# A change to a kernel

A Trainium2 kernel in raw Bass. Each change is traced through the code before it is run; then its result is given, and at the end why.

## The inputs

From the reference program:

~~~python
D_MODEL = 1024
BATCH = 1
SEQ = 512
DEPTH = 1
NSA_HEADS = 16
NSA_KV_GROUPS = 4
NSA_Q_PER_GROUP = NSA_HEADS // NSA_KV_GROUPS
NSA_HEAD_DIM = 64
CMP_BLOCK = 32
CMP_STRIDE = 16
CMP_HIDDEN = 4 * NSA_HEAD_DIM
SEL_BLOCK = 64
SEL_TOPK = 8
WINDOW = 512
Q_BLOCK = 64
SSM_D_INNER = 2 * D_MODEL
SSM_HEAD_DIM = 64
SSM_HEADS = SSM_D_INNER // SSM_HEAD_DIM
SSM_GROUPS = 4
SSM_STATE = 128
SSM_CONV = 4
SSM_CHUNK = 128
FFN_HIDDEN = 2816
FFN_CONV = 3
Q_W = NSA_HEADS * NSA_HEAD_DIM
KV_W = NSA_KV_GROUPS * NSA_HEAD_DIM
NSA_GATE_W = 3 * NSA_HEADS
SSM_BC_W = SSM_GROUPS * SSM_STATE
SSM_XBC_W = SSM_D_INNER + 2 * SSM_BC_W
IN_SIZES = (Q_W, KV_W, KV_W, KV_W, KV_W, KV_W, KV_W, NSA_GATE_W, SSM_D_INNER, SSM_XBC_W, SSM_HEADS, D_MODEL, D_MODEL)
IN_W = Q_W + 6 * KV_W + NSA_GATE_W + SSM_D_INNER + SSM_XBC_W + SSM_HEADS + 2 * D_MODEL
EPS = 1e-6
NEG_INF = -1e30
kernel_name = 'hybrid_nsa_ssd_convglu_block'
~~~

The reference program's inputs, by name, type and shape:

~~~text
x: float32 [1, 512, 1024]
norm1_w: float32 [1, 1024]
w_in: float32 [1, 1024, 9808]
nsa_q_gain: float32 [1, 64]
nsa_k_gain: float32 [1, 3, 64]
cmp_pe_k: float32 [1, 32, 64]
cmp_pe_v: float32 [1, 32, 64]
cmp_wk1: float32 [1, 2048, 256]
cmp_wk2: float32 [1, 256, 64]
cmp_wv1: float32 [1, 2048, 256]
cmp_wv2: float32 [1, 256, 64]
ssm_conv_w: float32 [1, 4, 3072]
ssm_conv_b: float32 [1, 3072]
ssm_dt_bias: float32 [1, 32]
ssm_a_log: float32 [1, 32]
ssm_d: float32 [1, 32]
ssm_norm_w: float32 [1, 2048]
w_proj_a: float32 [1, 1024, 1024]
w_proj_b: float32 [1, 2048, 1024]
w_out: float32 [1, 1024, 1024]
norm2_w: float32 [1, 1024]
ffn_w_up: float32 [1, 1024, 5632]
ffn_conv_w: float32 [1, 3, 5632]
ffn_conv_b: float32 [1, 5632]
ffn_w_down: float32 [1, 2816, 1024]
~~~

## The kernel

This version passes the check below. Parts that the changes do not touch are left out, as marked.

~~~python
from contextlib import ExitStack
import concourse.bass as bass
from concourse import mybir
F32 = mybir.dt.float32
F32R = mybir.dt.float32r
I32 = mybir.dt.int32
ALU = mybir.AluOpType
ACT = mybir.ActivationFunctionType
AX = mybir.AxisListType
ds = bass.ds
P = 128
T = 512
NT = T // P
D = 1024
KD = D // P
G = 4
R = 4
DH = 64
NH = G * R
NC = (T - 32) // 16 + 1
# ... lines 21 to 33 left out
CW, CB_, QG, KG = 0, 96, 120, 121
FW01, PEK, PEV = 0, 88, 104
FW2, FBI, N1, N2, SN = 0, 44, 88, 96, 104
PRE_BLOCKS = 13
GROUP_BLOCKS = 14
GATE_BLOCKS = 2 * KD
EARLY_GATES = 8
U_GRP = B_GRP = PRE_BLOCKS
U_GAT = B_GAT = PRE_BLOCKS + G * GROUP_BLOCKS
# ... lines 43 to 47 left out
OB, OC, OQ, OZ, OX = 0, 1, 2, 6, 10
# ... lines 49 to 53 left out
    before = [v for v in range(u) if slot_of(v) == slot_of(u)]
# ... lines 55 to 59 left out
        self.eng, self.sem, self.k = eng, sem, 0
# ... lines 61 to 65 left out
def program(nc, io, out, spill):
    with ExitStack() as ctx:
# ... lines 68 to 71 left out
        def sem(name):
            return ctx.enter_context(nc.semaphore(name))
# ... lines 74 to 84 left out
        pcol = sb("pcol", [P, 3, P])
# ... lines 86 to 158 left out
        zs = sb("zs", [P, NT, T], c=ph1)
# ... lines 160 to 169 left out
        ystage = cols_e(2, 4).rearrange("p (b t) -> p b t", b=4)
# ... lines 171 to 185 left out
        yT = [sb("yT_hi", [P, 24, T], F32R, ph2), sb("yT_lo", [P, 24, T], F32R, ph2)]
# ... lines 187 to 204 left out
        tb = [bank("t0"), bank("t1")]
        s0, s1, s2, ob = bank("s0"), bank("s1"), bank("s2"), bank("ob")
        w_loaded = [sem("w_loaded0"), sem("w_loaded1")]
        w_hi, w_lo, mm_done, g_rel = sem("w_hi"), sem("w_lo"), sem("mm_done"), sem("g_rel")
        x_loaded = [sem(f"x_loaded{i}") for i in range(NT)]
        n_loaded, pc_fill, pc_copied = sem("n_loaded"), sem("pc_fill"), sem("pc_copied")
        p_loaded, c_loaded, cst_ready, pe_added = (sem(n) for n in ("p_loaded", "c_loaded", "cst_ready", "pe_added"))
        const_ready, prow_zero = sem("const_ready"), sem("prow_zero")
        t_fill, t_rel = sem("t_fill"), sem("t_rel")
        act_seq, dve_seq, pool_seq = sem("act_seq"), sem("dve_seq"), sem("pool_seq")
        x_rstd, sumsq, xT_fill, h_hi, h_lo = (sem(n) for n in ("x_rstd", "sumsq", "xT_fill", "h_hi", "h_lo"))
        xn_ready = [sem(f"xn_ready{i}") for i in range(NT)]
        sp_in, sp_exp, sp_u, sp_ln, ea_log, adt_ready = (sem(n) for n in (
            "sp_in", "sp_exp", "sp_u", "sp_ln", "ea_log", "adt_ready"))
        hid_ready, kc_ready, gates_ready = (sem(n) for n in ("hid_ready", "kc_ready", "gates_ready"))
        r_hi, r_lo, kcs_hi = sem("r_hi"), sem("r_lo"), sem("kcs_hi")
        tokn_ready, gcopy_ready, vcg_ready = sem("tokn_ready"), sem("gcopy_ready"), sem("vcg_ready")
        v_hi, v_lo, pT_hi, pcT_hi = (sem(n) for n in ("v_hi", "v_lo", "pT_hi_done", "pcT_hi_done"))
        o_half, o_fold, hb_ready, cb_ready = sem("o_half"), sem("o_fold"), sem("hb_ready"), sem("cb_ready")
        c_fill, c_rel, tap_done, xd_ready = sem("c_fill"), sem("c_rel"), sem("tap_done"), sem("xd_ready")
# ... lines 225 to 231 stand in the diff
            "am_ready", "seg_fill", "seg_exp", "m_ready", "ymm"))
        am_lo, adt_split, qk_rooted, pcT_lo = sem("am_lo"), sem("adt_split"), sem("qk_rooted"), sem("pcT_lo")
        xdt_made, sq_summed = sem("xdt_made"), sem("sq_summed")
        xdt_ready, state_ready, yz_ready, ysq_done, yn_rstd, yn_ready = (sem(n) for n in (
            "xdt_ready", "state_ready", "yz_ready", "ysq_done", "yn_rstd", "yn_ready"))
        bar = [sem("phase1_over"), sem("phase2_over")]
        y_loaded = [sem(f"y_loaded{i}") for i in range(6)]
        yT_hi, yT_lo, xr_loaded = sem("yT_hi_done"), sem("yT_lo_done"), sem("xr_loaded")
        mrg_ready, m_hi, m_lo = sem("mrg_ready"), sem("m_hi"), sem("m_lo")
        x1T_fill, h2_hi, h2_lo, rrow_fill, rrow_ready = (sem(n) for n in (
            "x1T_fill", "h2_hi", "h2_lo", "rrow_fill", "rrow_ready"))
        x1_ready, x1_sumsq, x1_rstd, o_ready = (sem(n) for n in ("x1_ready", "x1_sumsq", "x1_rstd", "o_ready"))
# ... lines 244 to 258 stand in the diff
        x1T_banks = (s0, s1, s2, ob)
        xT_banks = (s0, s1, s2, ob, tb[1], gb[1], tb[0], s0)
        def gate_tile(s):
# ... lines 262 to 268 left out
        def x_unit(g, q):
            if q >= 4:
                return U_GRP + GROUP_BLOCKS * g + (OB, OC)[q - 4]
# ... lines 272 to 274 left out
        def rows_of(slot):
            cw, fw = io["ssm_conv_w"][0], io["ffn_conv_w"][0]
            return [((CW, cw.rearrange("w (b p) -> (w b) p", p=P), 96),
# ... lines 278 to 281 left out
                    ((N1, io["norm1_w"].rearrange("l (b p) -> (l b) p", p=P), 8),
                     (N2, io["norm2_w"].rearrange("l (b p) -> (l b) p", p=P), 8),
                     (SN, io["ssm_norm_w"].rearrange("l (b p) -> (l b) p", p=P), 16),
# ... lines 285 to 300 left out
        def _(sp):
            def load(u, parts):
                if u >= 2:
                    sp.wait_ge(w_lo, u - 1)
                for dst, src in parts:
                    sp.dma_start(dst, src).then_inc(w_loaded[u % 2], 16)
# ... lines 307 to 314 left out
            for i in range(NT):
                sp.dma_start(xt[:, i, :], x_v[:, i, :]).then_inc(x_loaded[i], 16)
            sides(0, w_in_cols(C_GATE, 48), 48, w_in_cols(C_DT, 80), 80)
            halves(1, w_in_cols(C_KC))
            sp.wait_ge(prow_zero, 1)
            for slot in range(2):
                for r0, src, n in rows_of(slot):
                    sp.dma_start(prow[r0:r0 + n, slot, :], src).then_inc(p_loaded, 16)
            for half in range(2):
                cols = slice(DH * half, DH * (half + 1))
                sp.dma_start(prow[QG:QG + 1, 0, cols], io["nsa_q_gain"]).then_inc(p_loaded, 16)
                sp.dma_start(prow[KG:KG + 3, 0, cols], io["nsa_k_gain"][0]).then_inc(p_loaded, 16)
            for q, name in enumerate(("ssm_dt_bias", "ssm_a_log")):
                sp.dma_start(drow[:, q, :], io[name].broadcast_to((P, SH))).then_inc(p_loaded, 16)
            sp.dma_start(drow[:, 2, :], io["ssm_d"].broadcast_to((P, SH))).then_inc(c_loaded, 16)
            halves(2, w_in_cols(C_KC + P))
            halves(3, w_in_cols(C_KC + 2 * P))
            def compressor(tiles, names):
                for tile, name in zip(tiles, names):
                    sp.dma_start(tile[:, :, :], io[name][0].rearrange("(k p) n -> p k n", p=P)).then_inc(c_loaded, 16)
# ... lines 335 to 343 left out
            def gate_unit(s):
                halves(s + (U_GAT - EARLY_GATES), w_in_cols(s * P + C_GA))
# ... lines 346 to 348 left out
            compressor(cw2, ("cmp_wk2", "cmp_wv2"))
            x_in(7, 0, 0)
            qkv(8, 0, 2)
# ... lines 352 to 357 stand in the diff
                halves(u0 + OC, w_in_cols(g * P + C_C))
                for b in range(4):
                    if g < G - 1:
                        qkv(u0 + OQ + b, g + 1, b)
                    else:
# ... lines 363 to 373 stand in the diff
                sp.dma_start(yT[1][:, 4 * i:4 * i + 4, :].bitcast(F32),
                             spill[4 * i:4 * i + 4].rearrange("k p t -> p k t")).then_inc(y_loaded[i], 16)
            sp.wait_ge(bar[0], 2)
# ... lines 377 to 383 stand in the diff
                    y_rows(0)
                y_rows(s - EARLY_GATES - 4)
            for m in range(KD):
# ... lines 387 to 399 left out
            sp.wait_ge(bar[1], 2)
            sp.wait_ge(mm_done, U_OUT)
            for i in range(NT):
                sp.dma_start(xres[:, i, :], x_v[:, i, :]).then_inc(xr_loaded, 16)
# ... lines 404 to 411 left out
            def store(n):
                h, i = n // NT, n % NT
                sp.wait_ge(o_ready, n + 1)
                sp.dma_start(out_v[:, i, D // 2 * h:D // 2 * (h + 1)], otile[i][:, :]).then_inc(out_done[i], 16)
# ... lines 416 to 421 left out
            for half in range(2):
                sp.wait_ge(o_ready, 2 * NT + half)
# ... lines 424 to 426 left out
            for i in range(NT):
                sp.wait_ge(out_done[i], 48 if i == NT - 1 else 32)
# ... lines 429 to 487 left out
        def _(pe):
# ... lines 489 to 491 left out
            def transposes(tau, par, pieces):
                fill(tau)
                for dst, src in pieces:
                    n = src.shape[0]
                    last = nc.tensor.transpose(dst, src, ident[0:n, 0:n])
                last.then_inc(t_fill, 1)
# ... lines 498 to 565 left out
            def block_of(u, between=None):
                gemm(u, u % 2, [(u, 8)], hT, between)
# ... lines 568 to 625 left out
            for g in range(G):
# ... lines 627 to 629 left out
                u0 = U_GRP + GROUP_BLOCKS * g
                def comp_scores(tiles):
                    pe.wait_ge(gcopy_ready, g + 1)
                    pe.wait_ge(r_lo, g * 6 + 8)
                    tau, par = T_(K_CS)
                    if tiles[0]:
                        fill(tau)
                    for i in tiles:
                        for r in range(R):
                            o = (i % 2 * R + r) * 64
                            ins = nc.tensor.matmul((tb[par] if i >= 2 else ob)[:, o:o + 64], qs[r][:, P * i:P * (i + 1)],
                                                   kcg[:, :, :].rearrange("p a c -> p (a c)"), start=True, stop=True)
                    if tiles[0]:
                        ins.then_inc(t_fill, 1)
                    else:
                        ins.then_inc(c_fill, 1)
                def scores(n):
                    r, br = n // 2, n % 2
                    for q, (bk, tiles) in enumerate(((s0, (3,)), (s1, (2,)), (s2, (1, 0)))):
                        if n:
                            pe.wait_ge(s_rel, g * SG + (3 * (n - 1) + q + 1))
                        for i in tiles:
                            o = 256 if i == 0 else 0
                            w = P * (i + 1)
                            for k in (khh[br], kll[br]):
                                ins = nc.tensor.matmul(bk[:, o:o + w], qs[r][:, P * i:P * (i + 1)], k[:, 0:w],
                                                       start=k is khh[br], stop=k is kll[br])
                        ins.then_inc(s_fill, 1)
                def weighted_values(n):
# ... lines 659 to 664 left out
                    for j in range(NT):
                        pe.wait_ge(t_rel, tau_of(g, K_UNIT[n] + min(j, 2)) + 1)
# ... lines 667 to 671 left out
                    if br:
                        pe.wait_ge(vcg_ready, g + 1)
                        pe.wait_ge(t_rel, tau_of(g, K_CMP + 1) + 1)
# ... lines 675 to 677 left out
                def first_scores():
                    pe.wait_ge(r_lo, g * 6 + 5)
                    pe.wait_ge(pc_copied, 1)
# ... lines 681 to 696 stand in the diff
                        scores(n + 1)
                    def comp_transposes():
                        pe.wait_ge(pc_ready, g + 1)
                        for q in range(2):
                            tau, par = T_(K_CMP + q)
# ... lines 702 to 704 left out
                    def p_transposes(ms):
                        pe.wait_ge(p_ready, g * 8 + (n + 1))
                        for m in ms:
                            tau, par = T_(K_UNIT[n] + m)
                            transposes(tau, par, [(tb[par][:, offT[j] - offT[m] + P * (i - j):offT[j] - offT[m] + P * (i - j + 1)],
                                                   prob[n % 2][:, off[i] + P * j:off[i] + P * (j + 1)])
                                                  for j in PIECES[m] for i in range(j, NT)])
                    at = {0: (2, 5), 7: (5, 7)}.get(n, (3, 6))
# ... lines 713 to 720 stand in the diff
                    if u in PAIRS or u - 1 in PAIRS:
                        half_pair(u, n % 2, between)
                    else:
                        block_of(u, between)
                def xz_transposes(c):
                    pe.wait_ge(xc_ready, g * 2 + 1)
                    tau, par = T_(K_XZ + c)
                    transposes(tau, par, [(tb[par][:, P * b:P * (b + 1)], xcx[:, b, P * c:P * (c + 1)])
                                          for b in range(4)])
                block_of(u0 + OX, {2: lambda: weighted_values(7), 3: lambda: xz_transposes(0), 4: lambda: xz_transposes(1),
# ... lines 731 to 742 left out
                for q in range(2):
                    tau, par = T_(K_BT + q)
# ... lines 745 to 750 left out
                def states(c):
                    tau, par = T_(K_ST + c)
                    pe.wait_ge(t_rel, tau_of(g, K_BT + 1) + 1)
# ... lines 754 to 756 left out
                block_of(u0 + OX + 1, {1: lambda: seg(0), 2: lambda: states(0), 3: lambda: seg(1), 4: lambda: states(1),
                                       6: lambda: states(2)})
                def step(k):
# ... lines 760 to 775 left out
                    if k % 2 == 1 and k < 7:
                        cc = c + 1
                        tau, par = T_(K_YO + c)
                        pe.wait_ge(state_ready, g * 3 + cc)
                        fill(tau)
                        nc.tensor.matmul(tb[par][:, :], xbc[:, 1, P * cc:P * (cc + 1)], state[:, cc - 1, :],
                                         start=True, stop=True).then_inc(t_fill, 1)
                block_of(u0 + OX + 2, {0: lambda: step(0), 2: lambda: step(1), 4: lambda: step(2), 6: lambda: step(3)})
# ... lines 784 to 792 stand in the diff
                block_of(U_GAT + b)
            for m2 in range(KD // 2):
                for j in range(2):
# ... lines 796 to 799 left out
            def wide_unit(u, rows, k0, banks, first, last, acc):
                pe.wait_ge(w_lo, u + 1)
                w, wl = wide(whi[slot_of(u)]), wide(wlo[slot_of(u)])
                for i in range(NT):
                    for kk in range(2):
                        hi, lo = (t[:, k0 + kk, P * i:P * (i + 1)] for t in rows)
# ... lines 806 to 862 left out
        def _(act):
# ... lines 864 to 871 left out
            def h_high(k):
                act.wait_ge(xT_fill, k + 1)
                nc.scalar.activation(hT[0][:, k, :], xT_banks[k][:, :], ACT.Copy,
                                     scale=pcol[:, 2, N1 + k:N1 + k + 1]).then_inc(h_hi, 1)
# ... lines 876 to 904 left out
            def stack_tokens(b):
# ... lines 906 to 908 left out
                for half in range(2):
# ... lines 910 to 912 left out
                    ins_ = nc.scalar.activation(cst[q][DH:P, gg, :], rows_[:, 1:T:2], ACT.Copy)
# ... lines 914 to 924 left out
            def first_tap(g, q):
                col = conv_col(g, q)
                act.wait_ge(g_rel, x_unit(g, q) + 1)
                nc.scalar.activation(conv_tile(q), raw_tile(q), ACT.Identity, scale=pcol[:, 0, col + 72 + CW:col + 73 + CW],
                                     bias=pcol[:, 0, col + CB_:col + CB_ + 1]).then_inc(tap_done, 1)
            def evac_tokens(u, h, keys):
# ... lines 931 to 934 left out
                if keys:
                    ins_ = nc.scalar.activation(sq_k[:, :, 2 * h:2 * h + 2, :], src[:, :, :, 0:DH], ACT.Square)
                else:
                    ins_ = nc.scalar.activation(sq[:, :, 2 * h:2 * h + 2, :], src, ACT.Square)
                ins_.then_inc(g_rel, 1)
# ... lines 940 to 945 left out
            nc.scalar.activation(spt[0][:, :, :], tb[1][:, :].rearrange("p (i n) -> p i n", i=NT)[:, :, 48:80],
                                 ACT.Copy).then_inc(t_rel, 1)
# ... lines 948 to 960 left out
            act.sem_inc(t_rel, 1)
            evac_x(0, 0)
            t_wait(3)
            nc.scalar.activation(hid[:, :, 0:NW], tb[1][:, :].rearrange("p (q n) -> p q n", q=4)[:, :, 0:NW],
                                 ACT.Copy).then_inc(t_rel, 1)
            t_wait(4)
            nc.scalar.activation(kv_c[:, :, :, :].rearrange("p q g d -> p (q g d)"), tb[0][0:NC, :], ACT.Copy).then_inc(t_rel, 1)
# ... lines 968 to 970 left out
            nc.scalar.activation(dec[:, :, :, :].rearrange("p q i h -> p (q i h)"), tb[1][:, 0:384], ACT.Exp).then_inc(t_rel, 1)
# ... lines 972 to 974 left out
            nc.scalar.activation(kcT[:, :, 0:NC], tb[0][:, 0:P].rearrange("p (g c) -> p g c", g=G)[:, :, 0:NC], ACT.Copy,
                                 scale=pcol[:, 0, KG:KG + 1]).then_inc(t_rel, 1)
            act.wait_ge(t_rel, TP)
            nc.scalar.activation(kcs[:, 0, :, :], kcT[:, :, :], ACT.Copy).then_inc(kcs_hi, 1)
# ... lines 979 to 985 stand in the diff
                                         scale=slopes[:, g * R + r:g * R + r + 1]).then_inc(cb_ready, 1)
            def spill_to(kt, src, stored):
                act.dma_start(spill[ds(kt, 1)].rearrange("a p t -> p (a t)"), src).then_inc(stored, 16)
            def y_square(g, c):
                act.wait_ge(yz_ready, g * 4 + (c + 1))
                if c:
                    act.wait_ge(ysq_done, g * 4 + c)
                nc.scalar.activation(junk[:, :], zs[:, c, :], ACT.Square, accum_out=stat[:, c:c + 1]).then_inc(ysq_done, 1)
            def y_scale(g):
# ... lines 995 to 1010 stand in the diff
            def value_high(br):
                nc.scalar.activation(vst[:, br, :, 0, :], tokq[:, 2 + br, :, DH:P], ACT.Copy).then_inc(v_hi, 1)
            for g in range(G):
                u0 = U_GRP + GROUP_BLOCKS * g
                def T_(k):
                    tau = tau_of(g, k)
                    return tau, tau % 2
                def evac_gate(u, dst):
                    act.wait_ge(mm_done, u + 1)
                    nc.scalar.activation(dst, gb[u % 2][:, :], ACT.Copy).then_inc(g_rel, 1)
                    hi(u + 3)
# ... lines 1022 to 1027 stand in the diff
                def evac_mid(n):
                    if n == 0:
                        act.wait_ge(v_lo, g * 2 + 2)
                    if n >= 4:
                        evac_z(n)
                    elif g < G - 1:
                        evac_tokens(u0 + OQ + n, n % 2, n >= 2)
                    else:
                        evac_gate(u0 + OQ + n, gate_tile(n))
                def evac_late(q):
                    if g < G - 1:
                        evac_x(g + 1, q)
                    else:
                        act.wait_ge(conv_done, G * 6)
                        evac_gate(u0 + OX + q, gate_tile(4 + q))
                def heads_high(e, g=g):
                    gain = HEADS[e][1]
                    tau = tau_of(g, K_BACK + e)
                    par = tau % 2
                    t_wait(tau)
                    if e in (1, 2):
                        nc.scalar.activation(khh[e - 1][:, :], tb[par][:, :], ACT.Copy,
                                             scale=pcol[:, 0, gain:gain + 1]).then_inc(r_hi, 1)
                    else:
                        r = 0 if e == 0 else 2
                        for rows in (slice(0, DH), slice(DH, P)):
                            nc.scalar.activation(qs[r + rows.start // DH][rows, :], tb[par][rows, :], ACT.Copy,
                                                 scale=pcol[rows, 0, gain:gain + 1]).then_inc(r_hi, 1)
# ... lines 1056 to 1072 left out
                def out_half(r):
# ... lines 1074 to 1077 left out
                    nc.scalar.activation(obuf[r // 2][to:to + DH, :], ob[fr:fr + DH, :], ACT.Copy).then_inc(o_half, 1)
                def o_out(pair):
                    act.wait_ge(o_fold, g * R + (2 * pair + 2))
                    spill_to(g * 2 + pair, obuf[pair][:, :], o_stored[pair])
                def exps(n, tiles=(3, 2, 1, 0)):
                    for i in tiles:
                        act.wait_ge(s_rel, g * SG + (3 * n + {3: 0, 2: 1, 1: 2, 0: 2}[i] + 1))
                        o, w = off[i], P * (i + 1)
                        nc.scalar.activation(prob[n % 2][:, o:o + w], sneg[n % 2][:, o:o + w], ACT.Exp, scale=-1.0,
                                             bias=negmx[n % 2][:, i:i + 1],
                                             accum_out=rsum[n % 2][:, i:i + 1]).then_inc(p_exp, 1)
                def am_low(k):
# ... lines 1090 to 1093 left out
                    for h in range(4):
                        e = g * SE + 4 * (k % 2) + h
                        ins_ = nc.scalar.activation(amask_lo[k % 2][:, h, :], tri_le[:, :], ACT.Copy,
                                                    scale=adtr[:, 1, k // 2, e:e + 1].bitcast(F32))
                    ins_.then_inc(am_lo, 1)
# ... lines 1099 to 1105 stand in the diff
                        act.wait_ge(conv_done, g * 6 + 4)
                        nc.scalar.activation(xcx[:, :, :], xcx[:, :, :], ACT.Silu).then_inc(xc_ready, 1)
                    if n in (2, 4, 6):
                        out_half(n // 2 - 1)
# ... lines 1110 to 1113 left out
                    for j in range(3):
                        tau, par = T_(K_UNIT[n] + j)
# ... lines 1116 to 1119 left out
                        nc.scalar.activation(pT[0][:, offT[j]:offT[j] + w], tb[par][:, 0:w], ACT.Copy).then_inc(pT_hi, 1)
# ... lines 1121 to 1127 left out
                    if n == 1:
                        for q in range(2):
                            tau, par = T_(K_CMP + q)
                            t_wait(tau)
                            for half in range(2):
                                rows = slice(DH * half, DH * (half + 1))
                                nc.scalar.activation(pcT[half][rows, 256 * q:256 * (q + 1)], tb[par][rows, 0:256],
                                                     ACT.Copy).then_inc(pcT_hi, 1)
# ... lines 1136 to 1144 left out
                act.wait_ge(g_rel, u0 + OX)
                nc.scalar.activation(zs[:, :, :], zs[:, :, :], ACT.Silu).then_inc(z_ready, 1)
# ... lines 1147 to 1151 left out
                for c in range(NT):
                    tau, par = T_(K_XZ + c)
                    t_wait(tau)
                    if c == 2:
                        t_wait(tau_of(g, K_XZ + 3))
                    nc.scalar.activation(xd[c], tb[par][:, :], ACT.Copy).then_inc(t_rel, 1)
# ... lines 1158 to 1160 left out
                act.wait_ge(t_rel, tau_of(g, K_BT))
                for q in range(2):
                    tau, par = T_(K_BT + q)
                    t_wait(tau)
                    nc.scalar.activation(Bt[:, 2 * q:2 * q + 2, :].rearrange("p c n -> p (c n)"), tb[par][:, 0:256],
                                         ACT.Copy).then_inc(t_rel, 1)
                def seg_e(k):
                    act.wait_ge(seg_fill, g * 8 + (k + 1))
                    if k >= 2:
                        act.wait_ge(ymm, g * 8 + (k - 1))
                    nc.scalar.activation(Ldec[k % 2][:, :, :].rearrange("p h n -> p (h n)"), (s1, s2)[k % 2][:, :],
# ... lines 1172 to 1178 stand in the diff
                    tau, par = T_(K_ST + c)
                    t_wait(tau)
                    dst = state[:, 0, :] if c == 0 else stc[:, c - 1, :]
                    nc.scalar.activation(dst, tb[par][:, :], ACT.Copy).then_inc(t_rel, 1)
# ... lines 1183 to 1196 left out
                        y_square(g, (k - 3) // 2)
                    if k == 5:
                        evac_late(2)
# ... lines 1200 to 1207 stand in the diff
            act.wait_ge(bar[0], 2)
            act.wait_ge(mm_done, U_GAT + 2)
            act.wait_ge(g_rel, B_GAT + 2)
            for s in range(EARLY_GATES + 2, GATE_BLOCKS):
                u = U_GAT - EARLY_GATES + s
# ... lines 1213 to 1216 left out
                if s - EARLY_GATES in early:
                    part = early[s - EARLY_GATES]
                    nc.scalar.activation(part, part, ACT.Sigmoid).then_inc(gates_ready, 1)
# ... lines 1220 to 1227 stand in the diff
                    u = U_MRG + 3 * m
                    act.wait_ge(mm_done, u + 1)
                    act.wait_ge(mrg_ready, m * 2 + 2)
                    nc.scalar.activation(pj[:, 0, :], gb[B_MRG % 2][:, :], ACT.Copy).then_inc(g_rel, 1)
# ... lines 1232 to 1236 left out
                    nc.scalar.activation(pj[:, 1, :], gb[(B_MRG + 1) % 2][:, :], ACT.Copy).then_inc(g_rel, 1)
                    hi(u + 5)
                    act.wait_ge(mrg_ready, m * 2 + 4)
                    nc.scalar.activation(mT[0][:, ds(m, 1), :].rearrange("p a t -> p (a t)"), hstage[j][:, :],
                                         ACT.Copy).then_inc(m_hi, 1)
# ... lines 1242 to 1251 left out
            def h2_high(k):
                act.wait_ge(x1T_fill, k + 1)
                nc.scalar.activation(h2T[0][:, k, :], x1T_banks[k % 4][:, :], ACT.Copy,
                                     scale=pcol[:, 2, N2 + k:N2 + k + 1]).then_inc(h2_hi, 1)
# ... lines 1256 to 1275 left out
            nc.scalar.activation(rrow[:, :], tb[0][:, :], ACT.Copy).then_inc(rrow_ready, 1)
# ... lines 1277 to 1293 left out
        def _(dve):
            seq = Count(dve, dve_seq)
            V = nc.vector
            def rsqrt(dst, src, n, scale, last=None):
# ... lines 1298 to 1304 left out
                for it in range(3):
# ... lines 1306 to 1311 left out
                    ins_ = V.scalar_tensor_tensor(out_, a, 1.5, y, ALU.add, ALU.mult)
# ... lines 1313 to 1354 left out
            def conv(g, q):
# ... lines 1356 to 1359 left out
                for s in range(1, 4):
                    if s > 1:
                        seq.fence()
                    ins_ = V.scalar_tensor_tensor(y_[:, s:T], x_[:, 0:T - s], w[3 - s], y_[:, s:T], ALU.mult, ALU.add)
# ... lines 1364 to 1454 left out
            def value_consts(g):
                for r in range(R):
                    seq.done(V.tensor_copy(vcg[g % 2][32 * r:32 * r + NC, r, :, :], vc_all[:, g, :, :].bitcast(F32)))
                    low = 32 * ((r + 2) % R)
                    ins_ = V.tensor_copy(vcg[g % 2][low:low + NC, r, 0, :], vc_all[:, g, 0, :].bitcast(F32))
# ... lines 1460 to 1478 left out
            for g in range(G):
                u0 = U_GRP + GROUP_BLOCKS * g
                def T_(k):
                    return tau_of(g, k)
                def rel(k):
                    dve.wait_ge(t_rel, T_(k) + 1)
# ... lines 1485 to 1508 left out
                def ttr(n):
                    r = n // 2
                    dve.wait_ge(hb_ready, g * R + r + 1)
                    for q, (bk, tiles) in enumerate(((s0, (3,)), (s1, (2,)), (s2, (1, 0)))):
                        dve.wait_ge(s_fill, g * SG + (3 * n + q + 1))
                        for i in tiles:
                            o, w = 256 if i == 0 else 0, P * (i + 1)
                            ins_ = V.tensor_tensor_reduce(sneg[n % 2][:, off[i]:off[i] + w], bk[:, o:o + w],
                                                          hbias[r % 2][:, P * (3 - i):T], -1.0, 3e38, ALU.add, ALU.min,
                                                          negmx[n % 2][:, i:i + 1])
                        ins_.then_inc(s_rel, 1)
# ... lines 1520 to 1525 left out
                for half in range(2):
                    if half:
                        dve.wait_ge(t_fill, T_(K_CS) + 1)
                    part = (ob, tb[T_(K_CS) % 2])[half][:, :].rearrange("p (n a c) -> p n a c", a=2, c=32)
                    rows = slice(8 * half, 8 * half + 8)
                    seq.done(V.tensor_tensor(cs3[:, rows, :], part[:, :, 0, 0:NC], cb3[:, rows, :], ALU.add))
                    seq.fence()
                    V.tensor_tensor(cs3[:, rows, :], part[:, :, 1, 0:NC], cs3[:, rows, :],
                                    ALU.add).then_inc((c_rel, t_rel)[half], 1)
                lo(u0 + 2)
                lo(u0 + 3)
                def comp_exponents():
# ... lines 1538 to 1541 left out
                    V.tensor_tensor(cs3, cs3, cstat[:, 0, :].unsqueeze(2).broadcast_to((P, NT * R, NC)),
                                    ALU.subtract).then_inc(c_sub, 1)
# ... lines 1544 to 1558 left out
                def scale(n):
# ... lines 1560 to 1564 left out
                    seq.fence()
                    for i in range(NT):
                        pr = prob[n % 2][:, off[i]:off[i] + P * (i + 1)]
                        ins_ = V.tensor_scalar(pr, pr, pscale[n % 2][:, i:i + 1], None, ALU.mult)
# ... lines 1569 to 1578 stand in the diff
                                        pT[0][:, offT[j]:offT[j] + w].bitcast(F32), ALU.subtract).then_inc(t_rel, 1)
                def cmp_low():
                    for q in range(2):
                        dve.wait_ge(pcT_hi, g * 4 + (2 * q + 2))
                        cols = slice(256 * q, 256 * (q + 1))
                        for half in range(2):
                            rows, other = (slice(DH * h, DH * (h + 1)) for h in (half, 1 - half))
                            V.tensor_tensor(pcT[half][other, cols], tb[T_(K_CMP + q) % 2][rows, 0:256],
                                            pcT[half][rows, cols].bitcast(F32), ALU.subtract).then_inc(pcT_lo, 1)
                        dve.wait_ge(pcT_lo, g * 4 + (2 * q + 2))
                        dve.sem_inc(t_rel, 1)
# ... lines 1590 to 1597 left out
                for n in range(8):
                    scale(n)
# ... lines 1600 to 1611 left out
                    if n == 5 and g < G - 1:
                        dve.wait_ge(g_rel, u0 + OQ + 4)
# ... lines 1614 to 1619 left out
                    if n == 7 and g < G - 1:
                        dve.wait_ge(g_rel, u0 + OQ + 2)
# ... lines 1622 to 1642 left out
                def combine(c):
# ... lines 1644 to 1650 left out
                    V.tensor_tensor(zs[:, c, :], xd[c], zs[:, c, :], ALU.mult).then_inc(yz_ready, 1)
                def from_state(c):
                    dve.wait_ge(t_fill, T_(K_YO + c - 1) + 1)
                    if c > 1:
                        dve.wait_ge(yz_ready, g * 4 + c)
                    V.tensor_tensor(heads(yoff[:, :]), heads(tb[T_(K_YO + c - 1) % 2][:, :]),
                                    bc(dec[:, 0, c, ds(g * SE, SE)]), ALU.mult).then_inc(t_rel, 1)
# ... lines 1658 to 1666 left out
                for k in range(6):
# ... lines 1668 to 1670 left out
                    if k < 3:
# ... lines 1672 to 1674 left out
                        else:
                            seq.done(V.tensor_tensor(heads(state[:, k, :]), heads(state[:, k - 1, :]),
                                                     bc(dec[:, 2, k, ds(g * SE, SE)]), ALU.mult))
# ... lines 1678 to 1680 left out
                    if k == 3:
                        lo(u0 + 13)
# ... lines 1683 to 1689 left out
                lo(u0 + 14)
# ... lines 1691 to 1695 left out
            lo(U_GAT + 1)
            lo(U_GAT + 2)
            lo(U_GAT + 3)
            dve.drain().then_inc(bar[0], 1)
            dve.wait_ge(bar[0], 2)
            dve.wait_ge(mm_done, U_GAT + 2)
            dve.sem_inc(mrg_ready, 2)
            for s in range(EARLY_GATES + 2, GATE_BLOCKS):
                lo(U_GAT - EARLY_GATES + s + 2)
# ... lines 1705 to 1710 stand in the diff
            dve.wait_ge(yT_hi, 6)
            part = yT[1][:, 20:24, :]
            V.tensor_tensor(part, part.bitcast(F32), yT[0][:, 20:24, :].bitcast(F32), ALU.subtract).then_inc(yT_lo, 1)
            dve.wait_ge(gates_ready, 2)
            for m2 in range(KD // 2):
                if m2 == 2:
                    dve.wait_ge(gates_ready, 3)
                for j in range(2):
                    m = m2 * 2 + j
                    def one(t, k):
                        return t[:, ds(k, 1), :].rearrange("p a t -> p (a t)")
# ... lines 1722 to 1731 left out
                    V.tensor_tensor(one(mT[1], m), hstage[j][:, :], one(mT[0], m).bitcast(F32), ALU.subtract).then_inc(m_lo, 1)
# ... lines 1733 to 1736 left out
            def h2_rest(k):
                dve.wait_ge(h2_hi, k + 1)
                V.scalar_tensor_tensor(h2T[1][:, k, :], x1T_banks[k % 4][:, :], pcol[:, 2, N2 + k:N2 + k + 1],
                                       h2T[0][:, k, :].bitcast(F32), ALU.mult, ALU.subtract).then_inc(h2_lo, 1)
# ... lines 1741 to 1827 left out
def kernel(**inputs):
# ... lines 1829 to 1838 left out
    spill = nc.dram_tensor("spill", (24, P, T), F32, kind="Internal").ap()
# ... lines 1840 to 1842 left out
~~~

## The check

Each version is built for the chip and then run in the instruction-level simulator with its race detector on. The run must end, and the outputs must be finite and agree with the reference within bounds. A version can fail by a data race, a semaphore race, a deadlock, NaN or inf, wrong values, a read of memory that it has not written, or a refusal by the build. The simulator fills memory that was never written with NaN and refuses most reads of bytes that still belong to an earlier tile.

## Change 1, to the kernel above

~~~diff
--- before.py
+++ after.py
@@ -225,7 +225,7 @@
         s_fill, s_rel, c_sub, c_exp, pc_ready = (sem(n) for n in (
             "s_fill", "s_rel", "c_sub", "c_exp", "pc_ready"))
         p_exp, p_ready, pv_done = sem("p_exp"), sem("p_ready"), sem("pv_done")
-        y_ready, z_ready = sem("y_ready"), sem("z_ready")
+        y_ready, z_ready, y_turned = sem("y_ready"), sem("z_ready"), sem("y_turned")
         o_stored, z_stored = [sem("o_stored0"), sem("o_stored1")], sem("z_stored")
         conv_done, xc_ready = sem("conv_done"), sem("xc_ready")
         am_ready, seg_fill, seg_exp, m_ready, ymm = (sem(n) for n in (
@@ -244,15 +244,14 @@
         x1_acc, o_acc, out_done = sem("x1_acc"), sem("o_acc"), [sem(f"out_done{i}") for i in range(NT)]
         silu_u, u_conv, a_ready, a_hi, a_lo = (sem(n) for n in (
             "silu_u", "u_conv", "a_ready", "a_hi", "a_lo"))
-        TP, TG = 7, 47
+        TP, TG = 7, 43
         SG = 8 * 3 + 1
-        K_BACK, K_CS, K_Y, K_CMP, K_XZ, K_BT, K_ST, K_YO = 0, 4, 5, 15, 35, 39, 41, 44
-        K_UNIT = [9, 12, 17, 20, 23, 26, 29, 32]
+        K_BACK, K_CS, K_CMP, K_XZ, K_BT, K_ST, K_YO = 0, 4, 11, 31, 35, 37, 40
+        K_UNIT = [5, 8, 13, 16, 19, 22, 25, 28]
         PIECES = ((0,), (1,), (2, 3))
         def tau_of(g, k):
-            if g == 0:
-                return TP + k - (4 if k >= K_Y + 4 else 0)
-            return TP + g * TG - 4 + (k - K_Y if g == G else k)
+            return TP + g * TG + k
+        TURNS = {1: 2, 2: 3, 3: 0, 4: 1}
         HEADS = ((0, QG), (2, KG + 1), (3, KG + 2), (1, QG))
         CONVS = (0, 1, 2, 3, 4, 5)
         tok_banks = [(s0, s1, s2, ob), (gb[B_UP % 2], gb[(B_UP + 1) % 2], tb[0], tb[1])]
@@ -352,6 +351,12 @@
             qkv(9, 0, 3)
             for q in range(1, 4):
                 x_in(9 + q, 0, q)
+            def y_out(gy, n, c):
+                sp.wait_ge(y_turned, gy * 4 + n)
+                rows = spill[8 + 4 * gy:12 + 4 * gy].rearrange("k p t -> (k p) t").rearrange("(b i) t -> i b t", i=32)
+                for a in range(4):
+                    sp.dma_start(rows[:, :, P * c + 32 * a:P * c + 32 * (a + 1)],
+                                 ystage[32 * a:32 * (a + 1), c, :].rearrange("i (b t) -> i b t", t=32)).then_inc(z_stored, 16)
             for g in range(G):
                 u0 = U_GRP + GROUP_BLOCKS * g
                 halves(u0 + OB, w_in_cols(g * P + C_B))
@@ -363,11 +368,15 @@
                         halves(u0 + OQ + b, w_in_cols(b * P + C_GA))
                 for b in range(4):
                     halves(u0 + OZ + b, w_in_cols(g * 512 + (C_Z + P * b)))
+                    if g and b:
+                        y_out(g - 1, b, TURNS[b])
                 for q in range(4):
                     if g < G - 1:
                         x_in(u0 + OX + q, g + 1, q)
                     else:
                         halves(u0 + OX + q, w_in_cols((4 + q) * P + C_GA))
+                    if g and q == 0:
+                        y_out(g - 1, 4, TURNS[4])
             for s in range(EARLY_GATES, EARLY_GATES + 5):
                 gate_unit(s)
             def y_rows(i):
@@ -377,7 +386,7 @@
             sp.wait_ge(mm_done, U_GAT + 2)
             for i in range(2):
                 sp.wait_ge(o_stored[i], 16 * (G + 1))
-            sp.wait_ge(z_stored, 64 * (G + 1))
+            sp.wait_ge(z_stored, 256 * (G - 1) + 128)
             for s in range(EARLY_GATES + 5, GATE_BLOCKS):
                 gate_unit(s)
                 if s == EARLY_GATES + 5:
@@ -681,16 +690,8 @@
                     if g:
                         pe.wait_ge(yz_ready, g * 4)
                     scores(0)
-                def y_transposes(gy, bs):
-                    pe.wait_ge(yn_ready, gy * 4 + 4)
-                    for b in bs:
-                        tau = tau_of(gy + 1, K_Y + b)
-                        transposes(tau, tau % 2, [(tb[tau % 2][:, P * c:P * (c + 1)], zs[:, c, P * b:P * (b + 1)])
-                                                  for c in range(NT)])
                 block_of(u0 + OB, {2: lambda: backs(2, g), 4: lambda: backs(3, g), 6: first_scores})
-                late_y = {6: lambda: y_transposes(g - 1, (0, 1)), 7: lambda: y_transposes(g - 1, (2,))} if g else {}
-                block_of(u0 + OC, {1: lambda: comp_scores((0, 1)), 3: lambda: comp_scores((2, 3)), 5: lambda: scores(1),
-                                   **late_y})
+                block_of(u0 + OC, {1: lambda: comp_scores((0, 1)), 3: lambda: comp_scores((2, 3)), 5: lambda: scores(1)})
                 for n in range(8):
                     r, br = n // 2, n % 2
                     if 0 < n < 7:
@@ -713,8 +714,6 @@
                     between = {at[0]: lambda: p_transposes((0, 1)), at[1]: lambda: p_transposes((2,))}
                     if n:
                         between[1] = lambda: weighted_values(n - 1)
-                    elif g:
-                        between[0] = lambda: y_transposes(g - 1, (3,))
                     if n == 1:
                         between[7] = comp_transposes
                     u = u0 + OQ + n
@@ -784,9 +783,15 @@
                 ahead = {3: lambda: backs(0, g + 1), 7: lambda: backs(1, g + 1)} if g < G - 1 else {}
                 block_of(u0 + OX + 3, {0: lambda: step(4), 2: lambda: step(5), 4: lambda: step(6), 6: lambda: step(7),
                                        **ahead})
-            block_of(U_GAT, {7: lambda: y_transposes(G - 1, (0,))})
-            block_of(U_GAT + 1, {0: lambda: y_transposes(G - 1, (1,)), 1: lambda: y_transposes(G - 1, (2,)),
-                                 2: lambda: y_transposes(G - 1, (3,))})
+            def y_transposes(bs):
+                pe.wait_ge(yn_ready, G * 4)
+                for b in bs:
+                    tau = tau_of(G, b)
+                    transposes(tau, tau % 2, [(tb[tau % 2][:, P * c:P * (c + 1)], zs[:, c, P * b:P * (b + 1)])
+                                              for c in range(NT)])
+            block_of(U_GAT, {7: lambda: y_transposes((0,))})
+            block_of(U_GAT + 1, {0: lambda: y_transposes((1,)), 1: lambda: y_transposes((2,)),
+                                 2: lambda: y_transposes((3,))})
             ya = [y[:, 0:8, :] for y in yT]
             yb_ = [y[:, 8:24, :] for y in yT]
             for b in range(2, GATE_BLOCKS - EARLY_GATES):
@@ -979,7 +984,6 @@
             act.wait_ge(t_fill, TP)
             act.sem_inc(o_stored[0], 16)
             act.sem_inc(o_stored[1], 16)
-            act.sem_inc(z_stored, 64)
             def comp_bias(g):
                 for r in range(R):
                     nc.scalar.activation(cbias[:, :, r, :], negdist_c[:, :, :], ACT.Copy,
@@ -995,16 +999,15 @@
                 act.wait_ge(yn_rstd, g + 1)
                 for c in range(2):
                     nc.scalar.activation(zs[:, c, :], zs[:, c, :], ACT.Copy, scale=rstd[:, c:c + 1]).then_inc(yn_ready, 1)
-            def y_back_out(g):
-                act.wait_ge(t_rel, tau_of(g + 1, K_Y))
+            def y_back_out():
                 for b in range(4):
-                    tau = tau_of(g + 1, K_Y + b)
+                    tau = tau_of(G, b)
                     t_wait(tau)
                     nc.scalar.activation(ystage[:, b, :], tb[tau % 2][:, :], ACT.Copy,
-                                         scale=pcol[:, 2, ds(g * 4 + (SN + b), 1)]).then_inc(y_ready, 1)
-                    act.wait_ge(y_ready, g * 4 + (b + 1))
+                                         scale=pcol[:, 2, ds((G - 1) * 4 + (SN + b), 1)]).then_inc(y_ready, 1)
+                    act.wait_ge(y_ready, b + 1)
                     act.sem_inc(t_rel, 1)
-                    spill_to(g * 4 + (8 + b), ystage[:, b, :], z_stored)
+                    spill_to((G - 1) * 4 + (8 + b), ystage[:, b, :], z_stored)
             def head_bias(g, r):
                 nc.scalar.activation(hbias[r % 2][:, :], negdist[:, :], ACT.Copy,
                                      scale=slopes[:, g * R + r:g * R + r + 1]).then_inc(hb_ready, 1)
@@ -1022,6 +1025,8 @@
                 def evac_z(n):
                     u, h, half = u0 + OQ + n, n % 2, n // 2 - 2
                     act.wait_ge(mm_done, u + 1)
+                    if g:
+                        act.wait_ge(y_turned, g * 4)
                     nc.scalar.activation(zs[:, 2 * h:2 * h + 2, 256 * half:256 * (half + 1)],
                                          gb[u % 2][:, :].rearrange("p (i n) -> p i n", i=2), ACT.Copy).then_inc(g_rel, 1)
                     hi(u + 3)
@@ -1099,7 +1104,6 @@
                 exps(0)
                 if g:
                     y_scale(g - 1)
-                    y_back_out(g - 1)
                 cs3 = cs[:, :, :, :].rearrange("p i r c -> p (i r) c")[:, :, 0:NC]
                 for n in range(8):
                     if n == 7:
@@ -1172,7 +1176,8 @@
                                          ACT.Exp).then_inc(seg_exp, 1)
                 am_low(1)
                 seg_e(0)
-                act.wait_ge(z_stored, 64 * (g + 1))
+                if g:
+                    act.wait_ge(z_stored, 256 * g)
                 for c in range(3):
                     if c == 1:
                         seg_e(1)
@@ -1200,8 +1205,8 @@
             y_square(G - 1, 3)
             evac_late(3)
             y_scale(G - 1)
-            act.wait_ge(z_stored, 64 * G)
-            y_back_out(G - 1)
+            act.wait_ge(z_stored, 256 * (G - 1))
+            y_back_out()
             for b in range(2):
                 evac_gate(U_GAT + b, gate_tile(EARLY_GATES + b))
             act.drain().then_inc(bar[0], 1)
@@ -1220,8 +1225,14 @@
                 if s < EARLY_GATES + 8:
                     i = s - EARLY_GATES - 2
                     act.wait_ge(y_loaded[i], 16)
-                    nc.scalar.activation(yT[0][:, 4 * i:4 * i + 4, :], yT[1][:, 4 * i:4 * i + 4, :].bitcast(F32),
-                                         ACT.Copy).then_inc(yT_hi, 1)
+                    if 2 <= i < 5:
+                        for k in range(4 * i, 4 * i + 4):
+                            ins_ = nc.scalar.activation(yT[0][:, k, :], yT[1][:, k, :].bitcast(F32), ACT.Copy,
+                                                        scale=pcol[:, 2, SN - 8 + k:SN - 7 + k])
+                    else:
+                        ins_ = nc.scalar.activation(yT[0][:, 4 * i:4 * i + 4, :], yT[1][:, 4 * i:4 * i + 4, :].bitcast(F32),
+                                                    ACT.Copy)
+                    ins_.then_inc(yT_hi, 1)
             for m2 in range(KD // 2):
                 for j in range(2):
                     m = m2 * 2 + j
@@ -1569,10 +1580,15 @@
                         if i < NT - 1:
                             seq.done(ins_)
                     ins_.then_inc(p_ready, 1)
+                def y_turn(n):
+                    c = TURNS[n]
+                    if n == 1:
+                        dve.wait_ge(yn_ready, g * 4)
+                    V.transpose(ystage[:, c, :], zs[:, c, :]).then_inc(y_turned, 1)
                 def p_low(n, js=range(3)):
-                    if n == 0 and g:
-                        rel(K_UNIT[0] - 1)
                     for j in js:
+                        if g and n in TURNS and j == 2:
+                            y_turn(n)
                         dve.wait_ge(pT_hi, g * 24 + (3 * n + j + 1))
                         w = piece_w[j]
                         V.tensor_tensor(pT[1][:, offT[j]:offT[j] + w], tb[T_(K_UNIT[n] + j) % 2][:, 0:w],
@@ -1705,6 +1721,13 @@
                 if s > EARLY_GATES + 2:
                     i = s - EARLY_GATES - 3
                     dve.wait_ge(yT_hi, i + 1)
+                    if 2 <= i < 5:
+                        for k in range(4 * i, 4 * i + 4):
+                            ins_ = V.scalar_tensor_tensor(yT[1][:, k, :], yT[1][:, k, :].bitcast(F32),
+                                                          pcol[:, 2, SN - 8 + k:SN - 7 + k],
+                                                          yT[0][:, k, :].bitcast(F32), ALU.mult, ALU.subtract)
+                        ins_.then_inc(yT_lo, 1)
+                        continue
                     part = yT[1][:, 4 * i:4 * i + 4, :]
                     V.tensor_tensor(part, part.bitcast(F32), yT[0][:, 4 * i:4 * i + 4, :].bitcast(F32),
                                     ALU.subtract).then_inc(yT_lo, 1)
~~~

### Trace

1. Hunks in order.
   - The `y_turned` semaphore is added.
   - The tau table is renumbered: TG goes from 47 to 43 and K_Y is dropped.
   - SP gains `y_out`: four DMAs from `ystage` to `spill` per call, on `z_stored`. Its calls sit in the z and x loops.
   - SP's final `z_stored` threshold changes.
   - PE drops `y_transposes` for groups 0 to 2 and keeps the one for group 3.
   - ACT drops `sem_inc(z_stored, 64)`, and `y_back_out` now serves only group 3.
   - `evac_z` gains a `y_turned` wait, and two ACT waits on `z_stored` change.
   - ACT and DVE apply the SN scale at the yT split for rows 8 to 19.
   - DVE gains `y_turn` inside `p_low`, and `rel(K_UNIT[0] - 1)` goes.

2. Tau table. K_BACK is 0-3, K_CS 4, unit 0 is 5-7, unit 1 is 8-10, CMP 11-12, units 2 to 7 run 13-30, XZ 31-34, BT 35-36, ST 37-39, YO 40-42. That is 43 slots, equal to TG. `tau_of(g, k)` = 7 + 43g + k has no gap between groups, and the tail uses 7 + 172 + b = 179..182. Parity is computed from tau in the printed group and tail slots, so the odd TG is harmless.

3. Does dropping `rel(K_UNIT[0] - 1)` lose the order of `t_rel` increments? Slot K_UNIT[0] - 1 is now K_CS, whose increment `(c_rel, t_rel)[half]` is made by DVE itself. The wait formerly guarded an ACT increment that no longer exists.

4. Does dropping `act.wait_ge(t_rel, tau_of(g + 1, K_Y))` matter for the tail? ACT increments `t_rel` for tau 179 after PE's transposes, which wait `yn_ready, G * 4`. That follows the last `yz_ready`, and the `from_state` increments of K_YO come from DVE before it. The dependency chain supplies the order.

5. Layout of the turned data. The Trainium skill's Vector page says the transpose there works on independent 32×32 blocks. So `ystage[32a+i, c, 32b+t]` = `zs[32a+t, c, 32b+i]`: channel 32b+i, token 128c+32a+t. `y_out` views spill rows as `(b i) t -> i b t` with i=32, so the destination `[i, b, P*c + 32a + t]` names the same channel and token. Shapes are [32, 16, 32] on both sides. The layout is right. The page's table gives a bf16 time and does not state a limit for fp32.

6. `y_turned` counting. In group g, `y_turn(n)` runs for n = 1..4, g = 1..3, bringing the count to (g-1)*4 + n. SP waits `gy * 4 + n` with gy = g-1: for g=1 these are 1, 2, 3 (b = 1..3) and then 4 (q = 0); for g=3 they are 9..12. Each call uses `TURNS[n]`, the same c that DVE turned at that n. The counts agree.

7. Could `evac_z(4)` wait for `y_turned >= g*4` while holding back the turn? `y_turn(4)` sits before the j=2 low part and needs `pT_hi` only for j = 0, 1 of unit 4. Where ACT calls `evac_mid(4)` is left out. Its `mm_done` wait needs block u0+OQ+4, which contains unit 4's third transposes, so the call must follow the j=0 evacuation at least. Whether it also follows j=1 is not printed, so nothing is claimed from it.

8. Are the reads of `zs` ordered? `y_turn(1)` waits `yn_ready, g * 4`, meaning all four scalings of group g-1, and later turns follow on the same queue. Overwriting by `evac_z` waits for all four turns. The tail overwrite of `ystage` follows ACT's wait for 768.

9. `ystage` reuse. ACT waits `z_stored, 256 * g` before the group's state evacuations. One `y_out` gives 4 DMAs × 16 = 64, and four calls give 256 per group, so the counts at g = 1, 2, 3 are 256, 512, 768. The next group's `y_turn(1)` needs `yn_ready` increments that ACT makes after that wait. Each threshold is the full sum, as the DMA page of the Trainium skill requires, since partial counts do not say which bytes landed. This part closes.

10. SN scale. ACT's i = 2..4 cover k = 8..19, columns SN-8+k = SN+0..SN+11, which are groups 0 to 2. The k = 20..23 rows were already scaled by `SN + b` with (G-1)*4. DVE forms raw*scale - hi over the same k, and `continue` skips only the unscaled branch. `yT_lo` still rises once per i.

11. Final threshold: `sp.wait_ge(z_stored, 256 * (G - 1) + 128)` = 768 + 128 = 896. Which increments exist? `y_out` contributes 3 groups × 4 calls × 4 DMAs × 16 = 768. `y_back_out()` is called once, and its loop `for b in range(4)` calls `spill_to(..., z_stored)` once per b, with `.then_inc(stored, 16)`: 4 × 16 = 64. The initial `act.sem_inc(z_stored, 64)` is removed. The total is 832.

12. Could another increment hide in unprinted lines? In the old code the seed 64 plus 16 spills × 16 = 256 gave 320, and the wait was `64 * (G + 1)` = 320. The printed increments accounted for the whole old threshold exactly, so no further contributor is implied. The y_out calls were recounted: `if g and b` fires for b = 1, 2, 3 and `q == 0` once, so 4 per group. 832 stands, 64 short of 896.

13. What follows the wait? SP sits before `gate_unit(s)` for s from EARLY_GATES + 5 and before the first `y_rows(0)`. With SP stuck, no weights for those gate blocks and no `y_loaded` arrive. ACT waits on `y_loaded[i], 16`, PE waits for the split weights, and DVE waits on `yT_hi`. Nobody can raise `z_stored` again, so the run stops there on every schedule.

14. Weighing: layout, counts of `y_turned`, the scale and the tau numbering hold up. The unseen place of `evac_mid(4)` stays open, and it too could only end in a stall. The certain fault is the threshold of 896 against 832 increments, so a hang at the start of phase 2 is forecast.

Verdict before the run: it deadlocks (chance of passing: 4 in 100).

### Result

The version deadlocked.

~~~text
DeadlockException: Deadlock detected!
simulate(): machine quiescent with 21 timeline(s) still parked — deadlock:
  core 0 I-10075: parked on SemWait { wait: SyncWait { sync_type: semaphore, id: 100, ant_name: Some("w_loaded0"), wait_mode: sem_ge_imm, wait_value: Some(1216), wait_reg: None }, receive_overhead_ns: 8 }
  core 0 I-12668: parked on SemWait { wait: SyncWait { sync_type: semaphore, id: 102, ant_name: Some("w_hi"), wait_mode: sem_ge_imm, wait_value: Some(75), wait_reg: None }, receive_overhead_ns: 7 }
[cut]
~~~

## Trying a fix

Steps 11 and 13 found it. The stop fits `gate_unit(13)`, unit 74, just behind SP's wait for 896 with 832 available: `w_loaded0` 1216 is 38 even units of 32, and `w_hi` 75 is that unit's split, likely awaited by DVE. The list is cut.

~~~diff
--- before.py
+++ after.py
@@ -387,5 +387,5 @@
             for i in range(2):
                 sp.wait_ge(o_stored[i], 16 * (G + 1))
-            sp.wait_ge(z_stored, 256 * (G - 1) + 128)
+            sp.wait_ge(z_stored, 256 * (G - 1) + 64)
             for s in range(EARLY_GATES + 5, GATE_BLOCKS):
                 gate_unit(s)
~~~

The threshold becomes 768 + 64 = 832, exactly every increment of `z_stored`, so SP passes only once all spilled rows have landed, and unit 74 then loads. The earlier waits for 256, 512 and 768 also match their full sums. The new risk is code never yet run to its end: the scaled split of rows 8 to 19 and the values of the turned layout. Both were checked by index in steps 5 and 10, so a pass is likely. Chance of passing: 88 in 100.

The patched version passed the check.

The pass confirms that 832 is reachable and that the code behind the wait, the scaled split of rows 8 to 19 included, gives values within bounds; the patched version was not run on a chip. The patch cures the fault: the wait still counts every increment, adds no order and gives up no part of the change. The printed lines show no other place to mend. That DVE awaits `w_hi` was a guess at left-out lines.

## Why change 1 failed

The rule comes from the code's own counts: a wait may not ask for more than all the increments that can precede it. Before the change the seed `act.sem_inc(z_stored, 64)` kept the final threshold `64 * (G + 1)` in reach. A chip would likely hang too, since the Trainium skill's page on debugging hangs lists unsatisfiable semaphore waits as a cause. Not run there.

The trace in hindsight. The forecast of a hang was right, and step 11 decided it; step 12's check of the old total holds.

Step 13 names waits on `y_loaded` and `yT_hi`. The message shows `w_loaded0` and `w_hi`, so ACT and DVE likely parked earlier, on the weights of unit 74; that order rests on left-out lines.

Step 7 left the place of `evac_mid(4)` open. The patched version keeps `evac_z` and its `y_turned` wait and ends its run, so in the simulator no stall came from it. The same pass supports the fp32 block transpose that step 5 left unsettled there, and settles neither on a chip.

To carry over. When a change replaces the DMAs that feed a counting semaphore and drops its seed increment, recount every increment that can still occur and compare the total with each absolute threshold, the final one included.
